# Ordering of the MLA query evacuation with the per-token RMS roots in the prepare phase of the hand-synchronised DiT trunk kernel

A Trainium2 kernel in raw Bass, reviewed for correctness before it was run.

## The reference

~~~python
import math
import jax
import jax.numpy as jnp
from jax import lax
import numpy as np
D_MODEL = 1024
BATCH = 1
SEQ = 1024
DEPTH = 2
GRID_W = 64
CTX_LEN = 256
N_GROUPS = 4
GROUP_W = D_MODEL // N_GROUPS
MIX_W = N_GROUPS * GROUP_W
N_H = 4
HEAD_DIM = GROUP_W // N_H
ROT_DIM = HEAD_DIM // 2
ROPE_THETA = 10000.0
Q_BLOCK = 128
DIFF_QK = HEAD_DIM // 2
MLA_Q_RANK = D_MODEL // 4
MLA_KV_RANK = D_MODEL // 8
MLA_NOPE = HEAD_DIM
MLA_ROPE = ROT_DIM
GLA_DK = HEAD_DIM // 2
GLA_GATE_RANK = 16
GLA_GATE_NORM = 16.0
RET_DK = HEAD_DIM // 2
CHUNK = 64
FFN_HIDDEN = -(-8 * D_MODEL // (3 * 256)) * 256
RMS_EPS = 1e-6
IN_SIZES = (
    N_H * 2 * DIFF_QK, N_H * 2 * DIFF_QK, N_H * HEAD_DIM,
    MLA_Q_RANK, MLA_KV_RANK, MLA_ROPE,
    N_H * GLA_DK, N_H * GLA_DK, N_H * HEAD_DIM, N_H * HEAD_DIM,
    GLA_GATE_RANK, GLA_GATE_RANK,
    N_H * RET_DK, N_H * RET_DK, N_H * HEAD_DIM, N_H * HEAD_DIM,
)
IN_WIDTH = sum(IN_SIZES)
IN_SPLITS = tuple(int(s) for s in np.cumsum(IN_SIZES)[:-1])
kernel_name = 'hybrid_parallel_group_dit_trunk'
def rms_norm(x, g):
    xf = x.astype(jnp.float32)
    y = xf * lax.rsqrt(jnp.mean(xf * xf, axis=-1, keepdims=True) + RMS_EPS)
    return (y * g.astype(jnp.float32)).astype(x.dtype)
def modulate(h, shift, scale):
    return h * (1.0 + scale) + shift
def axial_rope(rows, rot_dim):
    row = jnp.repeat(jnp.arange(rows, dtype=jnp.float32), GRID_W)
    col = jnp.tile(jnp.arange(GRID_W, dtype=jnp.float32), rows)
    n_freq = rot_dim // 4
    freqs = ROPE_THETA ** (-jnp.arange(n_freq, dtype=jnp.float32) / n_freq)
    ang = jnp.concatenate([row[:, None] * freqs, col[:, None] * freqs], axis=-1)
    return jnp.cos(ang), jnp.sin(ang)
def apply_rope(t, cos, sin):
    t1, t2 = jnp.split(t, 2, axis=-1)
    c, s = cos[:, None, :], sin[:, None, :]
    return jnp.concatenate([t1 * c - t2 * s, t1 * s + t2 * c], axis=-1).astype(t.dtype)
def attend(q, k, v, map_w):
    s = jnp.einsum('bqhmd,bkhmd->bhmqk', q, k).astype(jnp.float32)
    p = jax.nn.softmax(s, axis=-1)
    w = jnp.einsum('bhmqk,mh->bhqk', p, map_w.astype(jnp.float32))
    return jnp.einsum('bhqk,bkhd->bqhd', w.astype(v.dtype), v)
def blocked_attend(q, k, v, map_w):
    B, Lq = q.shape[:2]
    qb = q.reshape((B, Lq // Q_BLOCK, Q_BLOCK) + q.shape[2:]).swapaxes(0, 1)
    ob = lax.map(lambda qi: attend(qi, k, v, map_w), qb)
    return ob.swapaxes(0, 1).reshape((B, Lq) + ob.shape[3:])
def _chunks(t):
    B, L, H, d = t.shape
    return t.reshape(B, L // CHUNK, CHUNK, H, d).transpose(1, 0, 3, 2, 4)
def _unchunk(t):
    n, B, H, C, d = t.shape
    return t.transpose(1, 0, 3, 2, 4).reshape(B, n * C, H, d)
def gla_chunk_scan(q, k, v, log_a, state0):
    causal = jnp.tril(jnp.ones((CHUNK, CHUNK), dtype=bool))[:, :, None]
    def step(S, blk):
        qc, kc, vc, ac = blk
        b = jnp.cumsum(ac, axis=2)
        rel = jnp.where(causal, b[:, :, :, None, :] - b[:, :, None, :, :], -jnp.inf)
        scores = jnp.einsum('bhid,bhjd,bhijd->bhij', qc, kc, jnp.exp(rel))
        b_end = b[:, :, -1:, :]
        o = (jnp.einsum('bhij,bhje->bhie', scores, vc)
             + jnp.einsum('bhid,bhde->bhie', qc * jnp.exp(b), S))
        S_new = (jnp.exp(b_end)[:, :, 0, :, None] * S
                 + jnp.einsum('bhjd,bhje->bhde', kc * jnp.exp(b_end - b), vc))
        return S_new, o
    S_fin, out = lax.scan(step, state0, (_chunks(q), _chunks(k), _chunks(v), _chunks(log_a)))
    return _unchunk(out).astype(v.dtype), S_fin
def retention_chunk_scan(q, k, v, log_gamma, state0):
    pos = jnp.arange(CHUNK, dtype=jnp.float32)
    rel = pos[:, None] - pos[None, :]
    decay_in = jnp.exp(jnp.where(rel >= 0, rel * log_gamma[:, None, None], -jnp.inf))
    decay_q = jnp.exp((pos[None, :] + 1.0) * log_gamma[:, None])[None, :, :, None]
    decay_k = jnp.exp((CHUNK - 1.0 - pos[None, :]) * log_gamma[:, None])[None, :, :, None]
    decay_chunk = jnp.exp(CHUNK * log_gamma)[None, :, None, None]
    def step(S, blk):
        qc, kc, vc = blk
        inner = jnp.einsum('bhid,bhjd->bhij', qc, kc) * decay_in
        o = (jnp.einsum('bhij,bhje->bhie', inner, vc)
             + jnp.einsum('bhid,bhde->bhie', qc, S) * decay_q)
        S_new = decay_chunk * S + jnp.einsum('bhjd,bhje->bhde', kc * decay_k, vc)
        return S_new, o
    S_fin, out = lax.scan(step, state0, (_chunks(q), _chunks(k), _chunks(v)))
    return _unchunk(out).astype(v.dtype), S_fin
def bidirectional_scan(scan, ctx_in, lat_in, with_ctx):
    def rev(t):
        return jnp.flip(t, 1) if t.ndim == 4 else t
    qc, kc, vc, dcf, dcb = ctx_in
    ql, kl, vl, dlf, dlb = lat_in
    s0 = jnp.zeros((qc.shape[0], qc.shape[2], qc.shape[3], vc.shape[3]), jnp.float32)
    oc_f, sc_f = scan(qc, kc, vc, dcf, s0)
    oc_b, sc_b = scan(rev(qc), rev(kc), rev(vc), rev(dcb), s0)
    ol_f, _ = scan(ql, kl, vl, dlf, sc_f)
    ol_b, _ = scan(rev(ql), rev(kl), rev(vl), rev(dlb), sc_b)
    o_ctx = (oc_f + rev(oc_b)) if with_ctx else None
    return o_ctx, ol_f + rev(ol_b)
def diff_attention(p_ctx, p_lat, rope, lam_vecs, sub_g, lambda_init, with_ctx):
    def prep(q, k, v, rotate):
        B, L = q.shape[:2]
        q = q.reshape(B, L, 2 * N_H, DIFF_QK)
        k = k.reshape(B, L, 2 * N_H, DIFF_QK)
        if rotate:
            q, k = apply_rope(q, *rope), apply_rope(k, *rope)
        return (q.reshape(B, L, N_H, 2, DIFF_QK) * DIFF_QK ** -0.5,
                k.reshape(B, L, N_H, 2, DIFF_QK),
                v.reshape(B, L, N_H, HEAD_DIM))
    lq1, lk1, lq2, lk2 = lam_vecs.astype(jnp.float32)
    lam = jnp.exp(jnp.sum(lq1 * lk1)) - jnp.exp(jnp.sum(lq2 * lk2)) + lambda_init
    map_w = jnp.stack([jnp.ones((N_H,), jnp.float32), jnp.broadcast_to(-lam, (N_H,))])
    def finish(o):
        return (rms_norm(o, sub_g) * (1.0 - lambda_init)).reshape(o.shape[0], o.shape[1], GROUP_W)
    qc, kc, vc = prep(*p_ctx, False)
    ql, kl, vl = prep(*p_lat, True)
    o_lat = blocked_attend(ql, jnp.concatenate([kc, kl], 1), jnp.concatenate([vc, vl], 1), map_w)
    o_ctx = finish(attend(qc, kc, vc, map_w)) if with_ctx else None
    return o_ctx, finish(o_lat)
def latent_attention(p_ctx, p_lat, rope, q_g, kv_g, w_uq, w_ukv, with_ctx):
    scale = (MLA_NOPE + MLA_ROPE) ** -0.5
    def prep(q_c, kv_c, k_r, rotate):
        B, L = q_c.shape[:2]
        q = (rms_norm(q_c, q_g) @ w_uq).reshape(B, L, N_H, MLA_NOPE + MLA_ROPE)
        kv = (rms_norm(kv_c, kv_g) @ w_ukv).reshape(B, L, N_H, MLA_NOPE + HEAD_DIM)
        q_nope, q_rope = q[..., :MLA_NOPE], q[..., MLA_NOPE:]
        k_nope, v = kv[..., :MLA_NOPE], kv[..., MLA_NOPE:]
        k_rope = k_r[:, :, None, :]
        if rotate:
            q_rope, k_rope = apply_rope(q_rope, *rope), apply_rope(k_rope, *rope)
        k_rope = jnp.broadcast_to(k_rope, (B, L, N_H, MLA_ROPE))
        q = jnp.concatenate([q_nope, q_rope], -1)[:, :, :, None, :] * scale
        k = jnp.concatenate([k_nope, k_rope], -1)[:, :, :, None, :]
        return q, k, v
    map_w = jnp.ones((1, N_H), jnp.float32)
    qc, kc, vc = prep(*p_ctx, False)
    ql, kl, vl = prep(*p_lat, True)
    o_lat = blocked_attend(ql, jnp.concatenate([kc, kl], 1), jnp.concatenate([vc, vl], 1), map_w)
    def flat(o):
        return o.reshape(o.shape[0], o.shape[1], GROUP_W)
    o_ctx = flat(attend(qc, kc, vc, map_w)) if with_ctx else None
    return o_ctx, flat(o_lat)
def gated_linear_attention(p_ctx, p_lat, w_gate, b_gate, out_g, with_ctx):
    def prep(q, k, v, r, g_f, g_b):
        B, L = q.shape[:2]
        gates = [jax.nn.log_sigmoid((g @ w_gate[d] + b_gate[d]).astype(jnp.float32))
                 .reshape(B, L, N_H, GLA_DK) / GLA_GATE_NORM for d, g in enumerate((g_f, g_b))]
        return (q.reshape(B, L, N_H, GLA_DK) * GLA_DK ** -0.5, k.reshape(B, L, N_H, GLA_DK),
                v.reshape(B, L, N_H, HEAD_DIM), gates[0], gates[1]), r
    def finish(o, r):
        B, L = o.shape[:2]
        return (rms_norm(o, out_g) * jax.nn.silu(r).reshape(B, L, N_H, HEAD_DIM)).reshape(B, L, GROUP_W)
    ctx_in, r_c = prep(*p_ctx)
    lat_in, r_l = prep(*p_lat)
    o_ctx, o_lat = bidirectional_scan(gla_chunk_scan, ctx_in, lat_in, with_ctx)
    return (finish(o_ctx, r_c) if with_ctx else None), finish(o_lat, r_l)
def retention(p_ctx, p_lat, rope, decay_logits, out_g, with_ctx):
    log_gamma = jax.nn.log_sigmoid(decay_logits.astype(jnp.float32))
    def prep(q, k, v, g, rotate):
        B, L = q.shape[:2]
        q = q.reshape(B, L, N_H, RET_DK)
        k = k.reshape(B, L, N_H, RET_DK) * RET_DK ** -0.5
        if rotate:
            q, k = apply_rope(q, *rope), apply_rope(k, *rope)
        return (q, k, v.reshape(B, L, N_H, HEAD_DIM), log_gamma[0], log_gamma[1]), g
    def finish(o, g):
        B, L = o.shape[:2]
        return (rms_norm(o, out_g) * jax.nn.silu(g).reshape(B, L, N_H, HEAD_DIM)).reshape(B, L, GROUP_W)
    ctx_in, g_c = prep(*p_ctx, False)
    lat_in, g_l = prep(*p_lat, True)
    o_ctx, o_lat = bidirectional_scan(retention_chunk_scan, ctx_in, lat_in, with_ctx)
    return (finish(o_ctx, g_c) if with_ctx else None), finish(o_lat, g_l)
def hybrid_mixer(hc, hl, rope, lambda_init, with_ctx, w_in, diff_lam, diff_norm,
                 mla_q_norm, mla_kv_norm, mla_w_uq, mla_w_ukv,
                 gla_w_gate, gla_b_gate, gla_norm, ret_decay, ret_norm, w_out):
    pc = jnp.split(hc @ w_in, IN_SPLITS, axis=-1)
    pl = jnp.split(hl @ w_in, IN_SPLITS, axis=-1)
    dc, dl = diff_attention(pc[0:3], pl[0:3], rope, diff_lam, diff_norm, lambda_init, with_ctx)
    mc, ml = latent_attention(pc[3:6], pl[3:6], rope, mla_q_norm, mla_kv_norm, mla_w_uq, mla_w_ukv, with_ctx)
    gc, gl = gated_linear_attention(pc[6:12], pl[6:12], gla_w_gate, gla_b_gate, gla_norm, with_ctx)
    rc, rl = retention(pc[12:16], pl[12:16], rope, ret_decay, ret_norm, with_ctx)
    out_l = jnp.concatenate([dl, ml, gl, rl], axis=-1) @ w_out
    out_c = (jnp.concatenate([dc, mc, gc, rc], axis=-1) @ w_out) if with_ctx else None
    return out_c, out_l
def swiglu(h, w_in, w_out):
    gate, up = jnp.split(h @ w_in, 2, axis=-1)
    return (jax.nn.silu(gate) * up) @ w_out
def setup_inputs(seed: int = 0) -> dict:
    key = jax.random.key(seed)
    ks = jax.random.split(key, 22)
    def nrm(k, shape, s):
        return jax.random.normal(k, shape, jnp.float32) * s
    eps = 2.0 ** (-5.0 - np.arange(N_H))
    ret_logit = jnp.asarray(np.log((1.0 - eps) / eps).astype(np.float32))
    return {
        'x': nrm(ks[0], (BATCH, SEQ, D_MODEL), 1.0),
        'c': nrm(ks[1], (BATCH, D_MODEL), 1.0),
        'ctx': nrm(ks[2], (BATCH, CTX_LEN, D_MODEL), 1.0),
        'c_ctx': nrm(ks[3], (D_MODEL,), 1.0),
        'ada_w': nrm(ks[4], (DEPTH, D_MODEL, 6 * D_MODEL), 0.5 * D_MODEL ** -0.5),
        'ada_b': nrm(ks[5], (DEPTH, 6 * D_MODEL), 0.02),
        'norm_g': 1.0 + nrm(ks[6], (DEPTH, 4, D_MODEL), 0.02),
        'w_in': nrm(ks[7], (DEPTH, D_MODEL, IN_WIDTH), D_MODEL ** -0.5),
        'diff_lam': nrm(ks[8], (DEPTH, 4, DIFF_QK), 0.1),
        'diff_norm': 1.0 + nrm(ks[9], (DEPTH, HEAD_DIM), 0.02),
        'mla_q_norm': 1.0 + nrm(ks[10], (DEPTH, MLA_Q_RANK), 0.02),
        'mla_kv_norm': 1.0 + nrm(ks[11], (DEPTH, MLA_KV_RANK), 0.02),
        'mla_w_uq': nrm(ks[12], (DEPTH, MLA_Q_RANK, N_H * (MLA_NOPE + MLA_ROPE)), MLA_Q_RANK ** -0.5),
        'mla_w_ukv': nrm(ks[13], (DEPTH, MLA_KV_RANK, N_H * (MLA_NOPE + HEAD_DIM)), MLA_KV_RANK ** -0.5),
        'gla_w_gate': nrm(ks[14], (DEPTH, 2, GLA_GATE_RANK, N_H * GLA_DK), GLA_GATE_RANK ** -0.5),
        'gla_b_gate': nrm(ks[15], (DEPTH, 2, N_H * GLA_DK), 0.1),
        'gla_norm': 1.0 + nrm(ks[16], (DEPTH, HEAD_DIM), 0.02),
        'ret_decay': ret_logit + nrm(ks[17], (DEPTH, 2, N_H), 0.01),
        'ret_norm': 1.0 + nrm(ks[18], (DEPTH, HEAD_DIM), 0.02),
        'w_out': nrm(ks[19], (DEPTH, MIX_W, D_MODEL), MIX_W ** -0.5),
        'ffn_w_in': nrm(ks[20], (DEPTH, D_MODEL, 2 * FFN_HIDDEN), D_MODEL ** -0.5),
        'ffn_w_out': nrm(ks[21], (DEPTH, FFN_HIDDEN, D_MODEL), FFN_HIDDEN ** -0.5),
    }
def reference(x, c, ctx, c_ctx, ada_w, ada_b, norm_g, w_in, diff_lam, diff_norm,
              mla_q_norm, mla_kv_norm, mla_w_uq, mla_w_ukv, gla_w_gate, gla_b_gate,
              gla_norm, ret_decay, ret_norm, w_out, ffn_w_in, ffn_w_out):
    rows = x.shape[1] // GRID_W
    rope = axial_rope(rows, ROT_DIM)
    s_lat = jax.nn.silu(c)
    s_ctx = jax.nn.silu(c_ctx)
    xl, xc = x, ctx
    for l in range(DEPTH):
        with_ctx = l < DEPTH - 1
        lambda_init = 0.8 - 0.6 * math.exp(-0.3 * l)
        mod_l = jnp.split((s_lat @ ada_w[l] + ada_b[l])[:, None, :], 6, axis=-1)
        mod_c = jnp.split(s_ctx @ ada_w[l] + ada_b[l], 6, axis=-1)
        g = norm_g[l]
        hl = modulate(rms_norm(xl, g[0]), mod_l[0], mod_l[1])
        hc = modulate(rms_norm(xc, g[0]), mod_c[0], mod_c[1])
        mc, ml = hybrid_mixer(hc, hl, rope, lambda_init, with_ctx, w_in[l], diff_lam[l], diff_norm[l],
                              mla_q_norm[l], mla_kv_norm[l], mla_w_uq[l], mla_w_ukv[l],
                              gla_w_gate[l], gla_b_gate[l], gla_norm[l], ret_decay[l], ret_norm[l], w_out[l])
        xl = xl + mod_l[2] * rms_norm(ml, g[1])
        hl = modulate(rms_norm(xl, g[2]), mod_l[3], mod_l[4])
        xl = xl + mod_l[5] * rms_norm(swiglu(hl, ffn_w_in[l], ffn_w_out[l]), g[3])
        if with_ctx:
            xc = xc + mod_c[2] * rms_norm(mc, g[1])
            hc = modulate(rms_norm(xc, g[2]), mod_c[3], mod_c[4])
            xc = xc + mod_c[5] * rms_norm(swiglu(hc, ffn_w_in[l], ffn_w_out[l]), g[3])
    return xl
_drawn_inputs = setup_inputs
def setup_inputs(seed=0):
    import zlib
    import numpy as np
    out = dict(_drawn_inputs(seed))
    spreads = {}
    factors = {'diff_lam': 5.914,
     'diff_norm': 8.0,
     'mla_q_norm': 8.0,
     'mla_kv_norm': 8.0,
     'gla_b_gate': 5.286,
     'gla_norm': 8.0,
     'ret_norm': 8.0}
    for name, (base, spread) in spreads.items():
        noise = np.random.default_rng([zlib.crc32(name.encode()), seed]).standard_normal(out[name].shape)
        drawn = base * np.exp(spread * noise) if base else spread * noise
        out[name] = jnp.asarray(drawn.astype(out[name].dtype))
    for name, factor in factors.items():
        out[name] = (out[name] * factor).astype(out[name].dtype)
    return out
~~~

## The kernel before

This version failed with a data race:

~~~text
RaceCondition: Single-core race (core 0)
READ(region_35544_20_74) without proper synchronization with prior op WRITE(region_35544_20_74) which is DVE instruction #242, but this READ is only synchronized with DVE instructions through #239.
Prior Instruction I-12305 : DVE Reciprocal wait:S[squared]>=10 out=[dt.float32@region_35544_20_74_set+18:[[20, 128], [1, 2]]] in=[dt.float32@region_35520_20_73_set+18:[[20, 128], [1, 2]]]  update:S[roots]++1
Current Instruction I-12310 : DVE TensorScalarPtr wait:S[made2]>=10 out=[dt.float32@region_9216_384_62_set:[[384, 128], [96, 4], [1, 64]]] in=[dt.float32@psum_set+1536:[[4096, 128], [96, 4], [1, 64]], dt.float32@region_35544_20_74_set+18:[[20, 128], [1, 1]]] op0=AluOpType.mult reverse0=False op1=AluOpType.bypass reverse1=False apply_transpose=False is_tensor_scalar_addr=False is_scalar_tensor_tensor=False is_tensor_tensor_scan=False negate_second_output=False 
~~~

Parts that the change does not touch are left out, as marked.

~~~python
from contextlib import ExitStack
import concourse.bass as bass
from concourse import mybir
F32 = mybir.dt.float32
F32R = mybir.dt.float32r
ALU = mybir.AluOpType
ACT = mybir.ActivationFunctionType
AX = mybir.AxisListType
P = 128
BANK = 512
D = 1024
KD = D // P
CTX, LAT = 256, 1024
N = CTX + LAT
NT = N // P
CT = CTX // P
DEPTH = 2
NH = 4
HD = 64
DK = 32
QR, KVR = 256, 128
MQ = HD + DK
GR = 16
CH = 64
NC = N // CH
CC = CTX // CH
HID = 2816
KH = HID // P
EPS = 1e-6
GATE_NORM = 16.0
LIMIT = 80.0
SIZES = (("dq", 256), ("dk", 256), ("dv", 256), ("mq", QR), ("mkv", KVR), ("mr", DK), ("gq", 128), ("gk", 128),
         ("gv", 256), ("gr", 256), ("gf", GR), ("gb", GR), ("rq", 128), ("rk", 128), ("rv", 256), ("rg", 256))
COL = {}
IN_W = 0
# ... lines 36 to 38 left out
IN_CHUNKS = 8
IN_C = IN_W // IN_CHUNKS
ADA_FIRST = 2 * KD
ADA_M = BANK // P
ADA_HALF = BANK // 2
ADA_GROUPS = 4
MAPS = 3 * NH
OUTS = 2 * NH
R_H = 0
R_A = KD * N
R_QKD = R_A
R_GR = R_QKD + 4 * N
R_QM = R_GR + 4 * N
R_KM = R_QM + 4 * N
R_VM = R_KM + 4 * N
R_VD = R_VM + NT * 256
R_GZ = R_VD + NT * 256
R_B = R_GZ + 2 * N
ARENA = 50048
H_LO, H_HI = R_H, R_A
MIX_LO, MIX_HI = R_H, ARENA - KD * N
FFN_T = BANK
ACT_HI = R_A + KD * N
ACT_LO = ACT_HI + KH * FFN_T
W_AT = ACT_LO + KH * FFN_T
UNIT = KH // 2 * P
# ... lines 65 to 67 left out
def build(nc, t):
    ctx = ExitStack()
    with ctx:
        def sb(name, shape):
            return ctx.enter_context(nc.sbuf_tensor(name, shape, F32))
        made = {}
        def sem(name):
            if name not in made:
                made[name] = ctx.enter_context(nc.semaphore(name))
            return made[name]
        proj = nc.dram_tensor("proj", [N, IN_W], F32).ap()
        att = nc.dram_tensor("att", [N, 512], F32).ap()
        scans = nc.dram_tensor("scans", [N, 512], F32).ap()
        xdram = nc.dram_tensor("xdram", [P, KD, N], F32).ap()
# ... lines 82 to 103 left out
        psum = ctx.enter_context(nc.psum_tensor("psum", [P, 8 * BANK], F32))
# ... lines 105 to 156 left out
        X_AT = R_A + 2 * KD * N
        NORMS = [dict(y=None, pre=0, layer=0, c0=0)]
# ... lines 159 to 173 left out
        SQ_SUM, SQ_NEW = H_HI, H_HI + N
        N_SQ, N_TMP, N_RS = X_AT + KD * N, X_AT + (KD + 2) * N, X_AT + (KD + 4) * N
        WIN_LO, WIN_HI, WIN_OUT = Y1, Y1 + 2 * KD * IN_C, Y1 + 4 * KD * IN_C
# ... lines 177 to 194 left out
        WF = [[W_AT + (3 * half + i) * KD * P for i in range(3)] for half in range(2)]
        SILU_AT = W_AT + 6 * KD * P
# ... lines 197 to 205 left out
        T_IN = [region(R_H + j * IN_W, IN_W) for j in range(3)]
        _at[0] = R_H + 3 * IN_W
        T_RD, T_RM, T_RR = take(16, DK), [take(1, DK) for _ in range(2)], take(8, DK)
        T_GT = take(P, parts=2 * GR)
        T_MQ, T_MK = take(NH, MQ), take(NH, MQ)
        assert _at[0] <= R_A
        _at[0] = R_VD
        T_S = [(take(n, DK), take(n, DK)) for n in (16, 1, 8, NH)]
        T_QNT = take(3, P)
        T_SS, T_RS = take(NT, 2), take(NT, 2)
        assert _at[0] <= R_GZ
        SLOTS_IN = 3
# ... lines 218 to 224 left out
        E = [region(R_H + d * 4 * N, 4, N) for d in range(2)]
        KS, KDE, QD, QS = range(4)
        ORDER = list(range(CT - 1, -1, -1)) + list(range(NT - 1, CT - 1, -1))
        CHUNKS = list(range(CC - 1, -1, -1)) + list(range(NC - 1, CC - 1, -1))
        _at[0] = R_VD
        VR = [take(NH, HD) for _ in range(4)]
        QBD = [[take(NH, P)] for _ in range(2)]
        KDTR = [take(2, NH, DK) for _ in range(2)]
# ... lines 233 to 237 left out
        MB = [take(NH * P) for _ in range(2)]
        SBDG = [take(2, 2, NH, HD) for _ in range(2)]
        KDTG = [take(2, 2, P) for _ in range(2)]
        assert _at[0] <= R_B + 4 * N
        _at[0] = R_B + 4 * N
        SBDR = [take(2, NH, HD) for _ in range(2)]
        MF = [take(NH, P) for _ in range(2)]
        SO = [take(NH * HD) for _ in range(2)]
        RMASK, RTMP = take(NH, P), take(2, NH, P)
        QDR = [take(2, P) for _ in range(2)]
        ST_R = take(NT, 2, HD)
        edge = take(2 * P)
        assert _at[0] <= ARENA
        ST_G = region(R_GZ, NC, 2, HD)
        LOADS = 4 * NT
        _at[0] = R_H
        A_QM = take(NH, P, parts=MQ)
        A_PM = [take(N) for _ in range(2)]
        A_PD = [take(N) for _ in range(2)]
        A_PW = take(N)
        A_PT = [[take(NT, P) for _ in range(2)], [region(R_QKD + (2 + j) * N, NT, P) for j in range(2)]]
        A_OT = take(P)
        A_NM, A_L, A_RL, A_SC, A_LR = take(MAPS), take(MAPS), take(OUTS), take(NH), take(NH)
        STACK = 3 * DK
        K_STACK = [region_r(at, NH, N)[0:STACK] for at in (R_GR, R_GZ)]
        A_OUT = region(R_GZ + NH * N, NT, OUTS * HD)
        Q_AT = R_GZ + NH * N + NT * OUTS * HD
        Q_STACK = region_r(Q_AT, 2, NH, P)[0:STACK]
        Q_HI = Q_AT + 2 * NH * P
        assert Q_HI + 2 * N <= ARENA
        K_HI, K_LO = R_H, R_H + 2 * N
        assert _at[0] <= R_A
        TURNED = 6
        SLOTS = 3 * NH
        HALVES = 2 * SLOTS
        TURN_LAG, JOIN_LAG, VALUE_LAG, BACK_LAG = 8, 4, 8, 10
        PIECES = ((0, 4), (4, 8), (8, NT))
# ... lines 275 to 329 left out
        F_HM = [take(D) for _ in range(NT)]
        F_G = [take(512) for _ in range(NT)]
        F_SQ, F_OUTG = [take(D) for _ in range(2)], take(D)
        F_SS, F_RS = take(NT, 16), take(NT, 16)
        ADA_ROWS0 = region(R_B, ADA_FIRST * P)
        F_ADA = [take(KD, BANK) for _ in range(2)]
        F_ROWS = take(BANK)
        assert _at[0] <= MIX_HI
        PREP_CHUNKS = NT // 2
        FIN_CHUNKS = (7, 3)
# ... lines 340 to 345 left out
        P_ADA_AT = lam_at + 6 * DK
        P_ADA = [region(P_ADA_AT + j * KD * ADA_HALF, KD, ADA_HALF) for j in range(SLOTS_IN)]
        P_ROWS = region(P_ADA_AT + SLOTS_IN * KD * ADA_HALF, NT, ADA_HALF)
        T_SQ = region(P_ADA_AT + SLOTS_IN * KD * ADA_HALF + NT * ADA_HALF, QR + KVR)
        FIN_AFTER = ((0, 1, 3, 5, 7, 8, 9), (0, 2, 4))
# ... lines 351 to 357 left out
        FREE = {
# ... lines 359 to 547 left out
        def _(pe):
# ... lines 549 to 607 left out
            def prepare(l):
                pe.wait_ge(sem("small_in"), 160 * (l + 1))
                def turn_first(i):
                    T = l * NT + i
# ... lines 612 to 630 left out
                def multiply(i):
                    T = l * NT + i
# ... lines 633 to 642 left out
                def turn_last(i):
                    T = l * NT + i
# ... lines 645 to 815 left out
            def finish(l):
# ... lines 817 to 822 left out
                def turn_tile(i):
                    T = fin_base[l] + i
# ... lines 825 to 896 left out
        def _(act):
# ... lines 898 to 968 left out
            def prepare(l):
# ... lines 970 to 985 left out
                def keep_first(i):
                    T = l * NT + i
# ... lines 988 to 998 left out
                def keep_products(i):
                    T = l * NT + i
                    act.wait_ge(sem("made2"), T + 1)
                    act.wait_ge(sem("roots"), T + 1)
                    if i:
                        act.wait_ge(sem("turned3"), T)
# ... lines 1005 to 1177 left out
            def finish(l):
                first, second = fin_batches(l)
                def square(i):
# ... lines 1181 to 1183 left out
                    activation(F_SQ[i % 2], F_HM[i], ACT.Square).then_inc(sem("fin_sq"), 1)
                def roots(b):
                    i, end = b[0], b[-1] + 1
                    act.wait_ge(sem("fin_ss"), fin_base[l] + end)
# ... lines 1188 to 1205 left out
                for i in first:
                    square(i)
                roots(first)
                for i in first:
                    gate(i)
                for i, j in zip(first, second):
                    square(j)
                    if i:
                        keep(i - 1)
                roots(second)
                for j in second:
                    gate(j)
# ... lines 1218 to 1262 left out
                part(0, 0)
                part(0, 1)
                activation(silu_warm[:], eps[:], ACT.Silu)
                with act.Fori(1, KH) as u:
                    part(u, 0)
                    gate(u - 1)
                    part(u, 1)
                    product_part(u - 1)
                gate(KH - 1)
                product_part(KH - 1)
                handover("act", act)
            first_modulation()
            norm(0)
            for l in range(DEPTH):
                project(l)
                prepare(l)
                scan(l)
                stack(l)
                attend(l)
                finish(l)
                project_back(l)
                norm(2 * l + 1)
                for block_ in blocks(l):
                    hidden(l, block_)
                    project_back(l, block_)
                norm(2 * l + 2)
        @block.vector
        def _(dve):
            v = nc.vector
            free("dve", dve)
            v.memset(eps[:], EPS)
            for d in range(2):
                v.memset(seen[d][:], 0.0)
            v.memset(sil[:], 0.0)
            v.memset(ones[:], 1.0).then_inc(sem("const_set"), 1)
            dve.wait_ge(sem("const_in"), 16 * 7)
            def keep_modulation(src, first, n_m):
                return v.tensor_tensor(mods_f[:, bass.ds(first, n_m), :], src.rearrange("p (m s) -> p m s", s=2),
                                       ada_b[:, bass.ds(first, n_m)].unsqueeze(2).to_broadcast([P, n_m, 2]), ALU.add)
            def with_gain(l, row, gain):
                for st in range(2):
                    m = mods_v[:, l, row, :, st]
                    if row % 3 == 1:
                        v.scalar_tensor_tensor(out=m, in0=m, scalar=1.0, in1=gains_v[:, l, gain, :], op0=ALU.add, op1=ALU.mult)
                    else:
                        v.tensor_tensor(m, m, gains_v[:, l, gain, :], ALU.mult)
            def scan_constants():
                dve.wait_ge(sem("seen_in"), 16 * 6)
                between = rel[:, 0:CH]
                v.tensor_tensor(between, between, rel[:, CH:2 * CH], ALU.subtract)
                dve.drain()
                for c in range(2):
                    rows = slice(c * CH, (c + 1) * CH)
                    for e in range(2):
                        v.tensor_scalar(dist_v[rows, 0, e * CH:(e + 1) * CH], between[rows, :], float(CH * (e - c)), None, ALU.add)
                dve.drain()
                v.tensor_scalar(dist_v[:, 1, :], dist_v[:, 0, :], -1.0, 0.0, ALU.mult, ALU.max)
                dve.drain()
                v.tensor_scalar(dist_v[:, 0, :], dist_v[:, 0, :], 0.0, None, ALU.max)
                v.tensor_copy(steps[:, 3 * CH:4 * CH], steps[:, 2 * CH:3 * CH])
                v.tensor_scalar(steps[:, CH:2 * CH], steps[:, 0:CH], float(CH), None, ALU.add)
                dve.drain()
                v.tensor_scalar(steps[:, 2 * CH:3 * CH], steps[:, 2 * CH:3 * CH], float(CH), None, ALU.add)
                for d in range(2):
                    v.tensor_scalar(seen[d][:], seen[d][:], DK ** -0.5, None, ALU.mult)
            def first_modulation():
                v.tensor_copy(sel[:], ident[:, 0:2])
                for g in range(1, ADA_GROUPS):
                    at = g * P // ADA_GROUPS
                    dve.drain()
                    v.tensor_tensor(sel[:], sel[:], ident[:, at:at + 2], ALU.add)
                dve.drain().then_inc(sem("sel_ready"), 1)
                scan_constants()
                dve.wait_ge(sem("ada0_turned"), 1)
                keep_modulation(bank(4, 2 * ADA_FIRST), 0, ADA_FIRST)
                dve.drain()
                with_gain(0, 1, 0)
                handover("dve", dve)
            def rest(lo, x, hi):
                return v.tensor_tensor(lo, x, hi.bitcast(F32), ALU.subtract)
            def rest_of_h(i, k, c0):
                dve.wait_ge(sem("h_made"), KD * i + k + 1)
                shift = mods_v[:, NORMS[i]["pre_layer"], NORMS[i]["pre"], k]
                for st, a, b in streams(c0):
                    v.scalar_tensor_tensor(out=region_r(H_LO, KD, N)[:, k, a:b], in0=region(R_H, KD, N)[:, k, a:b],
                                           scalar=shift[:, st:st + 1], in1=region_r(H_HI, KD, N)[:, k, a:b].bitcast(F32),
                                           op0=ALU.add, op1=ALU.subtract)
            def norm(i):
                n = NORMS[i]
                c0 = n["c0"]
                x, h = region(X_AT, KD, N), region(R_H, KD, N)
                if n["y"] is not None:
                    y, r = region(n["y"], KD, N), region(N_RS, N)
                    dve.wait_ge(sem("rstd_ready"), rs_count[i] + 1)
                    for k in range(KD):
                        tmp = region(N_TMP, 2, N)[:, k % 2, :]
                        v.tensor_tensor(tmp[:, c0:N], y[:, k, c0:N], r[:, c0:N], ALU.mult)
                        dve.wait_ge(sem(f"x_in{k}"), 16 * (i + 1))
                        dve.drain()
                        for st, a, b in streams(c0):
                            last = v.scalar_tensor_tensor(out=x[:, k, a:b], in0=tmp[:, a:b],
                                                          scalar=mods_v[:, n["layer"], n["gate"], k, st:st + 1],
                                                          in1=x[:, k, a:b], op0=ALU.mult, op1=ALU.add)
                        last.then_inc(sem("x_new"), 1)
                if n["pre"] is not None:
                    pas = int(n["y"] is not None)
                    r = region(N_RS + pas * N, N)
                    dve.wait_ge(sem("rstd_ready"), rs_count[i] + pas + 1)
                    for k in range(KD):
                        dve.wait_ge(sem(f"x_in{k}"), 16 * (i + 1))
                        scale = mods_v[:, n["pre_layer"], n["pre"] + 1, k]
                        for st, a, b in streams(c0):
                            last = v.scalar_tensor_tensor(out=h[:, k, a:b], in0=x[:, k, a:b], scalar=scale[:, st:st + 1],
                                                          in1=r[:, a:b], op0=ALU.mult, op1=ALU.mult)
                        last.then_inc(sem("h_normed"), 1)
                        if k >= 1:
                            rest_of_h(i, k - 1, c0)
                    rest_of_h(i, KD - 1, c0)
                handover("dve", dve)
            def project(l):
                v.memset(wgate, 0.0).then_inc(sem("wgate_zero"), 1)
                def part(c, s):
                    dve.wait_ge(sem("win_hi"), l * IN_CHUNKS + c + 1)
                    lo = WIN_LO + s * KD * IN_C
                    rest(region_r(lo, KD * IN_C), region(lo, KD * IN_C), region_r(WIN_HI + s * KD * IN_C, KD * IN_C)
                         ).then_inc(sem("win_ready"), 1)
                def chunk(u, s, is_last):
                    for j in range(5):
                        n = 5 * s + j
                        if j == 2 and not is_last:
                            part(2 * u + s + 1, 1 - s)
                        if j == 0:
                            dve.wait_ge(sem("proj_out"), 16 * (l * IN_CHUNKS + 2 * u + s + 1))
                        dve.wait_ge(sem("in_made1"), l * 40 + u * 10 + n + 11)
                        v.tensor_copy(region(WIN_OUT, NT, IN_C)[:, 2 * j + 1, :], bank(2 + n % 2, IN_C)
                                      ).then_inc(sem("in_kept1"), 1)
                part(0, 0)
                with dve.Fori(0, IN_CHUNKS // 2 - 1) as u:
                    for s in range(2):
                        chunk(u, s, False)
                for s in range(2):
                    chunk(IN_CHUNKS // 2 - 1, s, s == 1)
                handover("dve", dve)
            def rotate(out, x, scratch, tok, nh, root=None):
                xc, xs = scratch
                half = DK // 2
                for y, w in ((xc, 0), (xs, 1)):
                    turn_by = rope_t[:, tok, w:w + 1, :].to_broadcast([P, nh, DK])
                    if root is None:
                        v.tensor_tensor(y, x, turn_by, ALU.mult)
                    else:
                        v.scalar_tensor_tensor(out=y, in0=x, scalar=root, in1=turn_by, op0=ALU.mult, op1=ALU.mult)
                dve.drain()
                v.tensor_tensor(out[:, :, 0:half], xc[:, :, 0:half], xs[:, :, half:DK], ALU.subtract)
                return v.tensor_tensor(out[:, :, half:DK], xc[:, :, half:DK], xs[:, :, 0:half], ALU.add)
            def prepare(l):
                dve.wait_ge(sem("small_in"), 160 * (l + 1))
                lam_q = lam_v.rearrange("p (m w d) -> p m w d", m=2, w=2)
                v.tensor_tensor(lam_p.rearrange("p (m d) -> p m d", m=2), lam_q[:, :, 0, :], lam_q[:, :, 1, :], ALU.mult)
                v.scalar_tensor_tensor(out=dec_t[:], in0=dec_in[:], scalar=-1.0, in1=dec_in[:], op0=ALU.mult, op1=ALU.max)
                dve.drain()
                v.tensor_reduce(lam_s[:], lam_p.rearrange("p (m d) -> p m d", m=2), AX.X, ALU.add
                                ).then_inc(sem("dec_abs"), 1)
                dve.wait_ge(sem("dec_ln"), l + 1)
                v.scalar_tensor_tensor(out=neg_lam[:], in0=lam_e[:, 1:2], scalar=-lambda_init(l), in1=lam_e[:, 0:1],
                                       op0=ALU.add, op1=ALU.subtract)
                v.scalar_tensor_tensor(out=log_dec[:], in0=dec_in[:], scalar=0.0, in1=dec_t[:], op0=ALU.min,
                                       op1=ALU.subtract).then_inc(sem("log_dec_ready"), 1)
                def rotate_diff(i):
                    dve.wait_ge(sem(f"tile_in{i % SLOTS_IN}"), 16 * filled(l, i))
                    if i:
                        dve.wait_ge(sem("turned1"), l * NT + i)
                    x = T_IN[i % SLOTS_IN][:, COL["dq"]:COL["dq"] + 16 * DK].rearrange("p (h d) -> p h d", h=16)
                    rotate(T_RD, x, T_S[0], i, 16).then_inc(sem("diff_roped"), 1)
                def roots(i):
                    dve.wait_ge(sem("squared"), l * NT + i + 1)
                    v.reciprocal(T_RS[:, i, :], T_SS[:, i, :]).then_inc(sem("roots"), 1)
                def keep_diff(i):
                    dve.wait_ge(sem("turned1"), l * NT + i + 1)
                    qk = region(R_QKD, 4, NT, P)
                    turned = bank(0).rearrange("p (j c) -> p j c", j=4)
                    v.tensor_scalar(qk[:, 0:2, i, :], turned[:, 0:2, :], DK ** -0.5, None, ALU.mult)
                    v.tensor_copy(qk[:, 2:4, i, :], turned[:, 2:4, :]).then_inc(sem("kept0"), 1)
                def keep_queries(i):
                    T = l * NT + i
                    if i:
                        dve.wait_ge(sem("turned3"), T)
                    dve.wait_ge(sem("rest_roped"), T + 1)
                    v.tensor_copy(T_MK[:, :, HD:MQ], T_RM[i % 2].to_broadcast([P, NH, DK]))
                    dve.wait_ge(sem("made2"), T + 1)
                    q = bank(3, NH * MQ).rearrange("p (h d) -> p h d", h=NH)
                    root = T_RS[:, i, 0:1]
                    v.tensor_scalar(T_MQ[:, :, 0:HD], q[:, :, 0:HD], root, None, ALU.mult)
                    rotate(T_MQ[:, :, HD:MQ], q[:, :, HD:MQ], T_S[3], i, NH, root).then_inc(sem("mq_ready"), 1)
                def keep_turned(i):
                    dve.wait_ge(sem("turned3"), l * NT + i + 1)
                    v.tensor_scalar(region(R_QM, 4, NT, P, parts=MQ)[:, :, i, :],
                                    bank(6, parts=MQ).rearrange("p (j c) -> p j c", j=4), MQ ** -0.5, None, ALU.mult
                                    ).then_inc(sem("kept6"), 1)
                steps_of(NT, [(2, keep_queries), (3, keep_turned), (1, keep_diff), (1, roots), (0, rotate_diff)])
                dve.wait_ge(sem("halves_turned"), l + 1)
                keep_modulation(bank(3, 4 * NT), ADA_M * prep_chunk[l], 2 * NT)
                handover("dve", dve)
            def scan(l):
                base = 2 * NT * l
                scale = DK ** -0.5
                gq, gk = (region(R_GR, 4, N)[:, j] for j in range(2))
                z = region(R_GZ, 2 * N)
                def gate_sizes():
                    v.scalar_tensor_tensor(out=region(R_H, 2 * N), in0=z, scalar=-1.0, in1=z, op0=ALU.mult, op1=ALU.max
                                           ).then_inc(sem("gate_abs"), 1)
                    v.memset(RESET, 1.0)
                    dve.drain()
                    v.memset(RESET.rearrange("p (c i) -> p c i", c=NC)[:, :, 0:1], 0.0)
                def gate_exponents(d):
                    x1, x2, x3 = (x.rearrange("p (c i) -> p c i", c=NC) for x in (T1, T2, T3))
                    if d == 0:
                        dve.wait_ge(sem("gate_ln"), l + 1)
                        v.scalar_tensor_tensor(out=z, in0=z, scalar=0.0, in1=region(R_H + 2 * N, 2 * N), op0=ALU.min,
                                               op1=ALU.subtract)
                        dve.drain()
                    else:
                        dve.wait_ge(sem("factors"), 2 * l + 1)
                    la = region(R_GZ, 2, N)[:, d, :]
                    v.tensor_tensor_scan(T1, RESET, la, 0.0, ALU.mult, ALU.add)
                    dve.drain()
                    if d == 0:
                        e, mid = x1, x1[:, :, CH // 2 - 1:CH // 2]
                    else:
                        v.tensor_tensor(la, T1, la, ALU.subtract)
                        dve.drain()
                        e = la.rearrange("p (c i) -> p c i", c=NC)
                        mid = e[:, :, CH // 2:CH // 2 + 1]
                    v.tensor_tensor(x2, e, mid.to_broadcast([P, NC, CH]), ALU.subtract)
                    v.tensor_tensor(x3, e, x1[:, :, CH - 1:CH].to_broadcast([P, NC, CH]), ALU.subtract)
                    dve.drain()
                    v.tensor_scalar(T2, T2, LIMIT * GATE_NORM, -LIMIT * GATE_NORM, ALU.min, ALU.max
                                    ).then_inc(sem("exponents"), 1)
                def end_keys(d):
                    dve.wait_ge(sem("factors"), 2 * l + d + 1)
                    last = v.scalar_tensor_tensor(out=E[d][:, KDE], in0=E[d][:, KDE], scalar=scale, in1=gk, op0=ALU.mult,
                                                  op1=ALU.mult)
                    if d:
                        last.then_inc(sem("keys_ready"), 1)
                def retention_mask():
                    dve.wait_ge(sem("fall_ready"), l + 1)
                    for d in range(2):
                        other = dist_v[:, 1 - d:2 - d, :].to_broadcast([P, NH, P])
                        v.scalar_tensor_tensor(out=RTMP[:, d], in0=other, scalar=0.0, in1=RTMP[:, d], op0=ALU.is_equal,
                                               op1=ALU.mult)
                    dve.drain()
                    v.tensor_tensor(RMASK, RTMP[:, 0], RTMP[:, 1], ALU.add)
                    dve.drain()
                    v.tensor_scalar(RMASK, RMASK, scale, None, ALU.mult)
                def decay_keys(n):
                    dve.wait_ge(sem("kt_turned"), base + n + 1)
                    if n == 0:
                        dve.wait_ge(sem("key_dec_ready"), l + 1)
                    if n >= 2:
                        dve.wait_ge(sem("u_made"), base + n - 1)
                    keys = bank(n % 2, P).rearrange("p (h k) -> p h k", h=NH)
                    for d in range(2):
                        fall = key_dec[:, d * NH:(d + 1) * NH].unsqueeze(2).to_broadcast([P, NH, DK])
                        last = v.scalar_tensor_tensor(out=KDTR[n % 2][:, d], in0=keys, scalar=scale, in1=fall, op0=ALU.mult,
                                                      op1=ALU.mult)
                    last.then_inc(sem("kdt_made0"), 1)
                def forward_states(g, n):
                    at = NT * g + n
                    dve.wait_ge(sem("u_made"), base + at + 1)
                    u = bank(2 + at % 2)
                    for c in range(2 if g else 1):
                        chunk = 2 * n + c if g else n
                        st = ST_G if g else ST_R
                        if chunk < (NC if g else NT) - 1:
                            fall = dec_v[:, 0, chunk:chunk + 1] if g else edge[:, P - 1:P]
                            v.scalar_tensor_tensor(out=st[:, chunk + 1, 0, :], in0=st[:, chunk, 0, :], scalar=fall,
                                                   in1=u[:, c * HD:(c + 1) * HD], op0=ALU.mult, op1=ALU.add)
                        last = dve.drain()
                    last.then_inc(sem("u_fwd"), 1)
                def backward_states(g, r):
                    at = NT * g + r
                    if r == 0:
                        dve.wait_ge(sem("u_bwd"), base + NT * g + CT)
                    elif r == CT:
                        dve.wait_ge(sem("u_bwd"), base + NT * g + NT)
                    order = CHUNKS if g else ORDER
                    for k in ((2 * r, 2 * r + 1) if g else (r,)):
                        if k:
                            c, before = order[k], order[k - 1]
                            fall = dec_v[:, 1, before:before + 1] if g else edge[:, P:P + 1]
                            st = ST_G if g else ST_R
                            v.scalar_tensor_tensor(out=st[:, c, 1, :], in0=st[:, before, 1, :], scalar=fall, in1=st[:, c, 1, :],
                                                   op0=ALU.mult, op1=ALU.add)
                            dve.drain()
                    dve.drain().then_inc(sem("states"), 1)
                def mask_scores(g, r):
                    at = NT * g + r
                    dve.wait_ge(sem("sc_made"), base + at + 1)
                    if at >= 2:
                        dve.wait_ge(sem("so_made"), base + at - 1)
                    rows = MF[r % 2].rearrange("p h i -> p (h i)")
                    if g:
                        v.tensor_tensor(rows, bank(r % 2), seen[0][:], ALU.mult)
                        last = v.tensor_tensor(MB[r % 2], bank(2 + r % 2), seen[1][:], ALU.mult)
                    else:
                        last = v.tensor_tensor(rows, bank(r % 2), RMASK.rearrange("p h i -> p (h i)"), ALU.mult)
                    last.then_inc(sem("scm_kept"), 1)
                gate_sizes()
                v.memset(ST_R[:, 0, 0, :], 0.0)
                v.memset(ST_R[:, ORDER[0], 1, :], 0.0)
                for n in range(NT + 1):
                    if n < NT:
                        decay_keys(n)
                    if n:
                        if n == 1:
                            dve.wait_ge(sem("edge_ready"), l + 1)
                        forward_states(0, n - 1)
                    if n == 2:
                        gate_exponents(0)
                retention_mask()
                backward_states(0, 0)
                for r in range(NT):
                    if r < NT - 1:
                        backward_states(0, r + 1)
                    mask_scores(0, r)
                    if r == 1:
                        gate_exponents(1)
                        end_keys(0)
                    if r == 6:
                        end_keys(1)
                        v.memset(ST_G[:, 0, 0, :], 0.0)
                        v.memset(ST_G[:, CHUNKS[0], 1, :], 0.0)
                        dve.drain()
                for n in range(NT):
                    forward_states(1, n)
                    if n in (1, 3):
                        d = n // 2
                        v.tensor_tensor(E[d][:, KS], E[d][:, KS], gk, ALU.mult).then_inc(sem("ks_ready"), 1)
                backward_states(1, 0)
                for r in range(NT):
                    if r < NT - 1:
                        backward_states(1, r + 1)
                    mask_scores(1, r)
                handover("dve", dve)
            def stack(l):
                qk = region(R_QKD, 4, N)
                dve.wait_ge(sem("qk_hi"), 2 * l + 1)
                rest(region_r(K_LO, 2, N), qk[:, 2:4, :], region_r(K_HI, 2, N))
                dve.wait_ge(sem("qk_hi"), 2 * l + 2)
                rest(region_r(R_QKD, 2, N), qk[:, 0:2, :], region_r(Q_HI, 2, N))
                dve.drain()
                for c in range(2):
                    for j in range(NH):
                        v.tensor_copy(K_STACK[c][DK:2 * DK, j, :], region_r(K_LO, 2, N)[j * DK:(j + 1) * DK, c, :].bitcast(F32))
                handover("dve", dve)
            def attend(l):
                for a in att_loops(l):
                    def greatest(m, i):
                        dve.wait_ge(sem("scored"), a.maps(i, m) + 1)
                        at = 3 * (m % 2) * BANK
                        v.tensor_reduce(A_NM[:, m:m + 1], psum[:, at:at + a.nk * P], AX.X, ALU.max, negate=True
                                        ).then_inc(sem("max_ready"), 1)
                    def join_maps(i, h):
                        m = 3 * h + 1
                        dve.wait_ge(sem("exp_done"), a.maps(i, m) + 2)
                        v.reciprocal(A_LR[:, h:h + 1], A_L[:, m + 1:m + 2])
                        dve.drain()
                        v.scalar_tensor_tensor(out=A_SC[:, h:h + 1], in0=A_L[:, m:m + 1], scalar=neg_lam[:, 0:1],
                                               in1=A_LR[:, h:h + 1], op0=ALU.mult, op1=ALU.mult)
                        dve.drain()
                        first, other = A_PD[h % 2][:, 0:a.nk * P], A_PW[:, 0:a.nk * P]
                        v.scalar_tensor_tensor(out=first, in0=other, scalar=A_SC[:, h:h + 1], in1=first, op0=ALU.mult,
                                               op1=ALU.add).then_inc(sem("maps_joined"), 1)
                    def keep_values(m, scores_of, i, h):
                        v.reciprocal(A_RL[:, 2 * h:2 * h + 2], A_L[:, 3 * h:3 * h + 2])
                        dve.drain()
                        if scores_of is not None:
                            dve.wait_ge(sem("scored"), a.maps(scores_of, m) + 1)
                        dve.wait_ge(sem("turned_back"), a.heads(i, h) + 1)
                        back = (3 * (m % 2) + 2) * BANK + 2 * P
                        for w in range(2):
# ... lines 1644 to 1657 left out
            def finish(l):
# ... lines 1659 to 1662 left out
                def sums(i):
                    dve.wait_ge(sem("fin_sq"), fin_base[l] + i + 1)
                    v.tensor_reduce(F_SS[:, i, :], F_SQ[i % 2].rearrange("p (h d) -> p h d", h=16), AX.X, ALU.add
                                    ).then_inc(sem("fin_ss"), 1)
                def roots(n, b):
                    dve.wait_ge(sem("fin_sqrt"), 2 * l + n + 1)
                    v.reciprocal(F_RS[:, b[0]:b[-1] + 1, :], F_SS[:, b[0]:b[-1] + 1, :])
# ... lines 1670 to 1693 left out
                for i in first:
                    sums(i)
                roots(0, first)
                for i, j in zip(first, second):
                    scale(i)
                    sums(j)
                    if i:
                        keep(i - 1)
                roots(1, second)
                for j in second:
                    scale(j)
# ... lines 1705 to 1772 left out
        def _(pool):
# ... lines 1774 to 1865 left out
            def prepare(l):
# ... lines 1867 to 1874 left out
                for i in range(NT):
                    T = l * NT + i
# ... lines 1877 to 1898 left out
def constants():
# ... lines 1900 to 1907 left out
    cos[CTX:] = np.tile(np.cos(ang), (1, 2))
    sin[CTX:] = np.tile(np.sin(ang), (1, 2))
# ... lines 1910 to 1922 left out
def laid_out(i):
# ... lines 1924 to 1954 left out
    r["out_g"] = np.concatenate([np.tile(a["diff_norm"], (1, NH)), one, np.tile(a["gla_norm"], (1, NH)),
                                 np.tile(a["ret_norm"], (1, NH))], 1)
    return r
def kernel(**inputs):
# ... lines 1959 to 1963 left out
    t = {n: nc.dram_tensor("in_" + n, a.shape, mybir.dt.from_np(a.dtype), kind="ExternalInput").ap() for n, a in arrays.items()}
    t["out"] = nc.dram_tensor("out_latent", (P, KD, LAT), F32, kind="ExternalOutput").ap()
# ... lines 1966 to 1970 left out
~~~

## The change

The prepare phase normalises MLA queries by scaling the raw projection with a per-token reciprocal root as the products leave PSUM. `roots(i)` computes the reciprocals on the Vector engine, and `keep_queries(i)` uses column 0 as a per-partition scalar for both the no-position part and the rotary part. The revision makes `keep_queries` wait on the `roots` semaphore for its own tile before reading the scalar. Every tile is then ordered explicitly, whatever other instructions the software pipeline places between the two steps.

~~~diff
--- before.py
+++ after.py
@@ -1449,8 +1449,9 @@
                         dve.wait_ge(sem("turned3"), T)
                     dve.wait_ge(sem("rest_roped"), T + 1)
                     v.tensor_copy(T_MK[:, :, HD:MQ], T_RM[i % 2].to_broadcast([P, NH, DK]))
                     dve.wait_ge(sem("made2"), T + 1)
+                    dve.wait_ge(sem("roots"), T + 1)
                     q = bank(3, NH * MQ).rearrange("p (h d) -> p h d", h=NH)
                     root = T_RS[:, i, 0:1]
                     v.tensor_scalar(T_MQ[:, :, 0:HD], q[:, :, 0:HD], root, None, ALU.mult)
                     rotate(T_MQ[:, :, HD:MQ], q[:, :, HD:MQ], T_S[3], i, NH, root).then_inc(sem("mq_ready"), 1)
~~~

## The check

The check is the build for the chip, then a run in the instruction-level simulator with its race detector on. The run must end, and the outputs must be finite and agree with the reference within bounds. The ways it can end:

A. it passes
B. a data race: two accesses to the same memory (SBUF, PSUM or DRAM) that nothing orders, a PSUM bank conflict among them
C. a semaphore race: a wait that different increments can meet, or an increment or clear that is not ordered with a wait and can change what the wait sees
D. deadlock or hang: instructions wait on each other for ever, whether the build finds the cycle, the simulator stops, or the run times out
E. NaN or inf turns up in an output or on the way
F. wrong values: finite, but they differ from the reference by more than the check allows
G. a read of memory that was never written or still holds another tile's data, or an access out of bounds
H. the build refuses the kernel: no space, an operand or instruction that the hardware rules do not allow, or a check of the builder such as low-precision accumulation
I. the chip stops the program with an error

## The review, before the run

**The reported race and the new wait.** The steps run as `(2, keep_queries), (3, keep_turned), (1, keep_diff), (1, roots), (0, rotate_diff)`. Reading the first number as a lag, `roots(i)` runs at step i+1 and `keep_queries(i)` at step i+2.

For i ≤ 8, `rotate_diff(i+1)` falls between them, and the `dve.drain()` in `rotate` orders the pair. For i = 9 there is no `rotate_diff(10)`, so nothing drains. That matches the report: offset 18 is 9·2 and the wait is `made2>=10`. The Trainium skill's VectorE page says program order on that engine does not make a read-after-write safe.

The added `dve.wait_ge(sem("roots"), T + 1)` names exactly the reciprocal of this tile.

**Counts.** The only increment of `roots` shown is the one on `v.reciprocal(T_RS[:, i, :], ...)`, once per tile. After tile i of layer l the count is l·10+i+1, which is T+1. In layer 1 the waits run from 11 to 20. No clear of the semaphore is shown. The Scalar engine already waits for the same value in `keep_products`, so the counting has a precedent.

**Deadlock.** The reciprocal precedes the wait by one pipeline step on the same queue. It needs only `squared` ≥ T+1, which the earlier run reached at T = 9. The wait adds no cycle. Several waits ahead of one instruction already occur in `decay_keys` and `keep_products`.

**Other hazards at the tail, i = 9.**
- Scratch `T_S[3]` is rewritten without a nearby drain. `turned3` ≥ 9 implies that the tensor engine consumed `mq_ready` of tile 8, which covers that tile's last reads. Counting back from reciprocal #242, the two `keep_diff(9)` instructions are #240 and #241, and `keep_turned(7)` is #239. The report's "through #239" is therefore beyond all of `keep_queries(8)`.
- `T_MQ` and `T_MK` are overwritten after the same `turned3` wait. Safe.
- The two `scalar_tensor_tensor` reads of `root` in `rotate` follow the waited instruction on the same engine. Safe.
- `rotate` drains before it combines `xc` and `xs`, and `mq_ready` rides on the last instruction. Safe.
- `keep_turned(9)` reads bank 6 after `turned3`. The closing `keep_modulation` reads bank 3 after `halves_turned`. Safe if the hidden tensor engine code writes that bank after `mq_ready` reaches 10.

**Layout and numerics.** `T_RS` is at 35544, 20 words long, and ends below `R_GZ` = 35840. Column 0 is the query root. Tokens sit on partitions, so a per-token scale after the matmul equals scaling before it. The change alters no arithmetic.

**Later phases, not reached by the failed run.**
- `ST_R` is seeded by memset and read in `forward_states(0, 0)`. `u_made` follows `kdt_made0`, which comes after the memset. Safe.
- `RMASK`'s last write is drained in `backward_states(0, 0)` before `mask_scores`. Safe.
- `gate_exponents` drains between its dependent steps. Safe.
- `norm` alternates `tmp` with a drain on every trip. Safe.
- `join_maps` and `keep_values` drain after each small reciprocal. Safe.
- `stack` drains before copying `K_LO`. Safe.

**Least trusted place.** This is the rest of the program after the first layer's prepare, much of which is hidden. In `finish`, `roots(n, b)` writes `F_RS` with a reciprocal that carries no increment in the visible lines, and `scale(i)` comes next. A drain there would be in the omitted lines. The tail of the Scalar engine's own prepare pipeline is also only partly visible. Another tail race of the same kind is the main alternative. Nothing visible shows one, and the visible later code is consistently drained.

Chances: A 0.68, B 0.17, C 0.02, D 0.02, E 0.01, F 0.06, G 0.02, H 0.01, I 0.01.

Forecast: A.

## The result

The version passed the check.

## Why

**The pair of runs decides.** The two versions differ in one line, `dve.wait_ge(sem("roots"), T + 1)` in `keep_queries`. Without it the race detector stopped the run; with it the check passed. In this program, then, that wait is enough to order the reported pair.

**Which trip lacked an order.** The write in the report is at offset 18 of a region with two columns per tile, so i = 9. The wait `made2>=10` gives T = 9, hence layer 0. The step list puts `roots(i)` at step i+1, before `rotate_diff(i+1)`, and `keep_queries(i)` at step i+2. For i = 0 to 8, the `dve.drain()` inside `rotate` stands between the write and the read.

For i = 9 there is no tile 10 to rotate, so nothing drains. The names fit: from I-12305 to I-12310 there is room for two waits, the `T_MK` copy, the `made2` wait and the multiply, and for no rotation. None of the waits ahead of the multiply (`turned3`, `rest_roped`, `made2`) covered the reciprocal. The old run accepted the same read for tiles 0 to 8, since it stopped only at tile 9.

**Why the count is right.** Only `v.reciprocal(T_RS[:, i, :], T_SS[:, i, :]).then_inc(sem("roots"), 1)` is seen to raise `roots`, once per tile. After tile i of layer l the value is 10·l + i + 1, which is T+1. Layer 0 waits for 1 to 10 and layer 1 for 11 to 20. A wait for T would have been met by the reciprocal of the tile before and would have left the race in place (not run). So would a wait written after the `v.tensor_scalar` that reads `root` (not run).

**Why it cannot hang.** The reciprocal comes first in code order on the same queue, one pipeline step earlier. It needs `squared` at T+1, and the failed run shows it issued for T = 9 with that wait.

**The other reads of `root`.** The two `scalar_tensor_tensor` in `rotate` also take the scalar. They follow the new wait on the same engine, so the single wait covers all three readers.

**Scratch and operand tiles at the same trip.** `T_S[3]`, `T_MQ` and `T_MK` are written again without a nearby drain. The report says the read was ordered through #239. Counting back from #242, `keep_diff(9)` takes #241 and #240 and `keep_turned(7)` takes #239, if the tool numbers these instructions consecutively. That lies past everything in `keep_queries(8)`. The figure holds at the multiply, after the `made2` wait; the `T_MK` copy comes before that wait, so the figure alone does not cover it. The pass shows no fault at any of the three.

**The rest of the program.** The failed run stopped with the Vector engine in layer 0's prepare, so the passing run is the only evidence for that engine's later phases. The visible code orders its short dependent steps with drains: `join_maps` after its reciprocal, `backward_states` after each state, `norm` between `tmp` and its use.

**What is not settled.** Which semaphore gave the order through #239 lies in omitted tensor-engine code. What orders the write of `F_RS` in `finish` against `scale(i)` is omitted too; the pass shows only that the detector found no fault there. Whether a drain in place of the wait would have passed was not run. The numeric margin against the reference is not shown.

## On a chip

The pass says nothing about chip timing, and no chip run is shown. The Trainium skill's page "VectorE: DVE Perf Modes" reports that a semaphore, or one intervening Vector instruction, removed the stale read of a per-partition scalar in the cases measured. The `T_MK` copy stood between this pair, so the old version might also have read correctly on a chip, but that was not run. The measured writers there did not include a reciprocal, and the same page says that AWS's compiler treats a same-engine read-after-write as needing a semaphore, so an intervening instruction is not something to rely on.

## The review in hindsight

The forecast was right. The deciding step was to work out why the detector first complained at tile 9: "For i = 9 there is no `rotate_diff(10)`, so nothing drains." That explained why tiles 0 to 8 had been accepted and why one wait could cure the reported pair. The count 10·l + i + 1 = T+1 and the position of the reciprocal earlier in the queue then closed the questions of a wrong value and of a hang.

Two steps were weaker than they read. "`turned3` ≥ 9 implies that the tensor engine consumed `mq_ready` of tile 8" rests on omitted code. What supports it is the #239 in the report, and the count back to `keep_queries(8)` in turn assumes consecutive numbering. The review also cited the VectorE page for the danger but not its finding that one intervening instruction removed the stale read in the measured cases. That does not change the check's verdict, though it matters for what the old version would do on a chip.

Placing the remaining doubt on a race in the unreached phases was sensible, because the earlier run had not tested them.

## What to carry to other kernels

In a software pipeline, check the last trips separately: a drain that belongs to a neighbouring stage may order a pair on every trip until that stage runs out of tiles. Here tiles 0 to 8 were ordered that way and tile 9 was not. Give a same-engine read of a freshly written scalar an explicit drain or its own wait, the wait with a value that counts this tile's write across all layers if nothing clears the semaphore between them. When a race report stops a run early, what follows it is untested until a later run gets through.
